# A change to a kernel

A Trainium2 kernel in Tile. Each change is traced through the code before it is run; then its result is given, and at the end why.

## The inputs

From the reference program:

~~~python
D_MODEL = 2048
BATCH = 1
SEQ = 512
DEPTH = 1
CTX_LEN = 256
GRID_W = 64
N_DIR = 2
MIX_WIDTH = D_MODEL
GLA_HEADS = 4
GLA_WIDTH = MIX_WIDTH // 2
GLA_DV = GLA_WIDTH // GLA_HEADS
GLA_DK = GLA_DV // 2
GLA_LR = 16
GLA_NORMALIZER = 16.0
MLSTM_HEADS = 4
MLSTM_WIDTH = MIX_WIDTH - GLA_WIDTH
MLSTM_DV = MLSTM_WIDTH // MLSTM_HEADS
MLSTM_DK = MLSTM_DV // 2
CHUNK = 64
D_FF = 128 * ((8 * D_MODEL // 3 + 127) // 128)
CONV_K = 3
EPS = 1e-6
PROJ_SIZES = (GLA_HEADS * GLA_DK, GLA_HEADS * GLA_DK, GLA_WIDTH, GLA_WIDTH, GLA_LR,
              MLSTM_HEADS * MLSTM_DK, MLSTM_HEADS * MLSTM_DK, MLSTM_WIDTH, MLSTM_WIDTH,
              N_DIR * 2 * MLSTM_HEADS)
PROJ_WIDTH = sum(PROJ_SIZES)
PROJ_SPLITS = tuple(int(s) for s in np.cumsum(PROJ_SIZES)[:-1])
kernel_name = 'hymba_gla_mlstm_convffn_prefix_block'
_drawn_inputs = setup_inputs
def setup_inputs(seed: int = 0) -> dict:
    key = jax.random.key(seed)
    ks = jax.random.split(key, 20)
    f32 = jnp.float32
    L = DEPTH
    def nrm(k, shape, s):
        return jax.random.normal(k, shape, f32) * s
    gate_base = jnp.array([0.0, 3.0], f32)[None, None, :, None]
    return {
        'x': nrm(ks[0], (BATCH, SEQ, D_MODEL), 1.0),
        'c': nrm(ks[1], (BATCH, D_MODEL), 1.0),
        'ctx': nrm(ks[2], (BATCH, CTX_LEN, D_MODEL), 1.0),
        'c_ctx': nrm(ks[3], (D_MODEL,), 1.0),
        'w_mod': nrm(ks[4], (L, D_MODEL, 6 * D_MODEL), D_MODEL ** -0.5),
        'b_mod': nrm(ks[5], (L, 6 * D_MODEL), 0.01),
        'g_norm1': 1.0 + nrm(ks[6], (L, D_MODEL), 0.05),
        'g_norm2': 1.0 + nrm(ks[7], (L, D_MODEL), 0.05),
        'w_in': nrm(ks[8], (L, D_MODEL, PROJ_WIDTH), D_MODEL ** -0.5),
        'gla_w_lr': nrm(ks[9], (L, N_DIR, GLA_LR, GLA_HEADS * GLA_DK), GLA_LR ** -0.5),
        'gla_b_lr': nrm(ks[10], (L, N_DIR, GLA_HEADS * GLA_DK), 0.1),
        'mlstm_b_gate': gate_base + nrm(ks[11], (L, N_DIR, 2, MLSTM_HEADS), 0.1),
        'gla_g_norm': 1.0 + nrm(ks[12], (L, GLA_DV), 0.05),
        'mlstm_g_norm': 1.0 + nrm(ks[13], (L, MLSTM_DV), 0.05),
        'w_out': nrm(ks[14], (L, MIX_WIDTH, D_MODEL), MIX_WIDTH ** -0.5),
        'w_up': nrm(ks[15], (L, D_MODEL, 2 * D_FF), D_MODEL ** -0.5),
        'conv_w': nrm(ks[16], (L, CONV_K, CONV_K, D_FF), 1.0 / CONV_K),
        'conv_b': nrm(ks[17], (L, D_FF), 0.01),
        'w_down': nrm(ks[18], (L, D_FF, D_MODEL), D_FF ** -0.5),
        'g_final': 1.0 + nrm(ks[19], (D_MODEL,), 0.05),
    }
def setup_inputs(seed=0):
    import zlib
    import numpy as np
    out = dict(_drawn_inputs(seed))
    spreads = {}
    factors = {'b_mod': 2.802,
     'gla_b_lr': 2.848,
     'gla_g_norm': 3.113,
     'mlstm_g_norm': 4.485,
     'conv_b': 21.515}
    for name, (base, spread) in spreads.items():
        noise = np.random.default_rng([zlib.crc32(name.encode()), seed]).standard_normal(out[name].shape)
        drawn = base * np.exp(spread * noise) if base else spread * noise
        out[name] = __import__('jax').numpy.asarray(drawn.astype(out[name].dtype))
    for name, factor in factors.items():
        out[name] = (out[name] * factor).astype(out[name].dtype)
    return out
~~~

## The kernel

This version passes the check below. Parts that the changes do not touch are left out, as marked.

~~~python
from contextlib import ExitStack, nullcontext
import numpy as np
import concourse.bacc as bacc
import concourse.bass as bass
import concourse.tile as tile
from concourse import mybir
from concourse._compat import with_exitstack
from concourse.bass_utils import run_bass_kernel_spmd
F32 = mybir.dt.float32
F32R = mybir.dt.float32r
U8 = mybir.dt.uint8
AF = mybir.ActivationFunctionType
ALU = mybir.AluOpType
PSUM = bass.MemoryType.PSUM
P = 128
D = 2048
KT = D // P
KP = KT // 2
T = 512
TJ = T // P
TC = 256
CJ = TC // P
H = 4
DK = 128
DV = 256
ROWS, GW = 8, 64
FF = 5504
NF = FF // P
EPS = 1e-6
SCALE = DK ** -0.5
DECAY = 1.0 / 16.0
LEVELS = [1, 2, 4, 8, 16, 32, 64]
QUADS = [4] * 10 + [3]
GROUPS = [[0, 1], [2, 3], [4, 5], [6, 7], [8, 9, 10]]
GLA_COLS = {"q": 0, "k": 512, "v": 1024, "g": 2048, "lr": 3072}
ML_COLS = {"q": 3088, "k": 3600, "v": 4112, "g": 5136, "lr": 6160}
C_ID, C_LS, C_US, C_SEG = (P * i for i in range(4))
C_SA = C_SEG + T
C_ONE = C_SA + 32
C_END = C_ONE + 1
def constants():
    c = np.zeros((P, C_END), np.float32)
    i = np.arange(P)
    c[:, C_ID : C_ID + P] = np.eye(P)
    c[:, C_LS : C_LS + P] = i[:, None] > i[None, :]
    c[:, C_US : C_US + P] = i[:, None] < i[None, :]
    c[:, C_SEG : C_SEG + T] = np.arange(T) % P > 0
    c[:, C_SA : C_SA + 32] = i[:, None] % 32 == np.arange(32)[None, :]
    c[:, C_ONE] = 1.0
    return c
def masks():
    m = np.zeros((P, len(LEVELS), P), np.float32)
    a, z = np.arange(P)[:, None], np.arange(P)[None, :]
    for n, b in enumerate(LEVELS):
        m[:, n, :] = (a // (2 * b) == z // (2 * b)) & (a // b != z // b)
    return m
@with_exitstack
def block_kernel(ctx: ExitStack, tc: tile.TileContext, a: dict, out: bass.AP):
    nc = tc.nc
    V, S, G, PE = nc.vector, nc.scalar, nc.gpsimd, nc.tensor
    def pool(stack, name, bufs=1, space=None):
        if space is None:
            return stack.enter_context(tc.tile_pool(name=name, bufs=bufs))
        return stack.enter_context(tc.tile_pool(name=name, bufs=bufs, space=space))
    def sub(o, x, y):
        V.tensor_tensor(out=o, in0=x, in1=y, op=ALU.subtract)
    def mul(o, x, y):
        V.tensor_tensor(out=o, in0=x, in1=y, op=ALU.mult)
    def add(o, x, y):
        V.tensor_tensor(out=o, in0=x, in1=y, op=ALU.add)
    def split(hi, lo, x):
        S.copy(hi, x)
        sub(lo, x, hi.bitcast(F32))
    pinned = [False]
    def mm(*args, **kw):
        ins = PE.matmul(*args, **kw)
        if pinned[0]:
            tc.keep_in_program_order(ins)
    def mm3(o, ah, al, bh, bl, start, stop, **kw):
        mm(o, ah, bh, start=start, stop=False, **kw)
        mm(o, ah, bl, start=False, stop=False, **kw)
        mm(o, al, bh, start=False, stop=stop, **kw)
    keep = pool(ctx, "keep")
    cst = keep.tile([P, C_END], F32, name="cst")
    cols = keep.tile([P, 148], F32, name="cols")
    msk = keep.tile([P, len(LEVELS), P], U8, name="msk")
    csil = keep.tile([P, KT], F32, name="csil")
    modc = {n: keep.tile([P, KT], F32, name=f"mod{n}") for n in (2, 3, 4, 5)}
    wraw = pool(ctx, "wraw", 4)
    whi = pool(ctx, "whi", 2)
    wlo = pool(ctx, "wlo", 2)
    actp = pool(ctx, "actp")
    yp = pool(ctx, "yp")
    psA = pool(ctx, "psA", 6, PSUM)
    psB = pool(ctx, "psB", 2, PSUM)
    def cc(off, n=P, p=P):
        return cst[0:p, off : off + n]
    ident = cc(C_ID)
    ones = cst[:, C_ONE : C_ONE + 1].to_broadcast([P, P])
    gn1, gn2, gnf, gnh = cols[:, 0:16], cols[:, 16:32], cols[:, 128:144], cols[:, 144:148]
    bmod = cols[:, 32:128]
    def acc(name, shape=(P, T)):
        return psA.tile(list(shape), F32, name=name, tag="acc")
    def psb(name, shape=(P, T)):
        return psB.tile(list(shape), F32, name=name, tag="psb")
    def ytile(k, name, shape=(P, T)):
        return yp.tile(list(shape), F32, name=name, tag=f"y{k}")
    def acttile(k, part, name):
        return actp.tile([P, T], F32R, name=name, tag=f"a{part}{k}")
    def rsqrt(v, t, o):
        S.activation(t, v, AF.Ln)
        S.activation(o, t, AF.Exp, scale=-0.5)
        mul(t, o, o)
        mul(t, t, v)
        V.tensor_scalar(out=t, in0=t, scalar1=-0.5, scalar2=1.5, op0=ALU.mult, op1=ALU.add)
        mul(o, o, t)
    def mean_eps(v, ps, n):
        V.tensor_scalar(out=v, in0=ps, scalar1=1.0 / n, scalar2=EPS, op0=ALU.mult, op1=ALU.add)
    fillers = []
    loads, rate = [0], [3]
    def load_split(src, name, n=2, w=512):
        raw = wraw.tile([P, n, w], F32, name=f"raw_{name}", tag="raw")
        hi = whi.tile([P, n, w], F32R, name=f"hi_{name}", tag="hi")
        lo = wlo.tile([P, n, w], F32R, name=f"lo_{name}", tag="lo")
        nc.sync.dma_start(raw, src)
        with tc.high_priority():
            split(hi, lo, raw)
        loads[0] += 1
        for _ in range(rate[0] + (loads[0] % 4 == 0)):
            if fillers:
                fillers.pop(0)()
        return hi, lo
    def unit(src, name, xh, xl, n=4):
        accs = [acc(f"{name}_{i}") for i in range(n)]
        for kp in range(KP):
            wh, wl = load_split(src[kp], f"{name}_{kp}", w=P * n)
            for i in range(n):
                for kk in range(2):
                    k = 2 * kp + kk
                    mm3(accs[i], wh[:, kk, P * i : P * i + P], wl[:, kk, P * i : P * i + P],
                        xh[k], xl[k], k == 0, k == KT - 1)
        return accs
    def mod_load(region, n):
        raws = []
        for q in range(4):
            raws.append((wraw if q == 3 else mraw).tile([P, 4, 256], F32, name=f"raw_m{region}_{n}_{q}", tag="raw"))
            nc.sync.dma_start(raws[q], a["w_mod1"][8 * region + n, q])
        return raws
    def mod_rows(region, n, raws):
        bank = psb(f"ps_m{region}_{n}")
        ps = bank[:, 0:256]
        for q in range(4):
            for g in range(4):
                mm(ps[32 * g : 32 * g + 32, :], cact[:, 4 * q + g, :], raws[q][:, g, :],
                   start=(q == 0), stop=(q == 3), skip_group_check=True)
        rows = tmp.tile([P, 256], F32, name=f"rows_m{region}_{n}", tag="rows")
        with tc.high_priority():
            S.copy(rows, ps)
        return bank, rows
    def mod_cols(region, n, bank, rows):
        pc = bank[:, 256:260].rearrange("p (b c) -> p b c", c=2)
        for b in range(2):
            mm(pc[:, b, :], rows[:, P * b : P * b + P], cc(C_SA, 2), start=True, stop=True)
        with tc.high_priority():
            for b in range(2):
                k = 2 * n + b
                if region == 1:
                    V.tensor_scalar(out=scol[:, k, :], in0=pc[:, b, :], scalar1=bp1[:, k : k + 1],
                                    scalar2=gn1[:, k : k + 1], op0=ALU.add, op1=ALU.mult)
                else:
                    V.tensor_scalar(out=shcol[:, k, :], in0=pc[:, b, :], scalar1=bmod[:, k : k + 1],
                                    scalar2=None, op0=ALU.add)
    def mod_chunk(region, n, k, parts):
        name = f"m{region}_{n}_{k}"
        raw = mod_tile("raw", k, name)
        nc.sync.dma_start(raw, a["w_mod2"][region - 2, n, k])
        if k == 0:
            parts += [mod_tile("sum", i, name) for i in range(2)]
        dv, po = parts
        c = csil[:, k : k + 1]
        with tc.high_priority():
            if k == 0:
                V.tensor_scalar(out=dv, in0=raw, scalar1=c, scalar2=None, op0=ALU.mult)
            elif k == 1:
                S.activation(po, raw, AF.Copy, scale=c)
            elif k % 2 == 0:
                V.scalar_tensor_tensor(out=dv, in0=raw, scalar=c, in1=dv, op0=ALU.mult, op1=ALU.add)
            else:
                S.activation(raw, raw, AF.Copy, scale=c)
                G.tensor_tensor(out=po, in0=po, in1=raw, op=ALU.add)
        if k == KT - 1:
            G.tensor_tensor(out=po, in0=po, in1=dv, op=ALU.add)
    def mod_end(region, n, parts):
        po = parts[1]
        ps = psb(f"mc{region}_{n}", (P, 4))
        for i in range(4):
            tc.keep_in_program_order(PE.matmul(ps[:, i : i + 1], po[:, P * i : P * i + P], cst[:, C_ONE : C_ONE + 1],
                                               start=True, stop=True))
        o = modc[region][:, 4 * n : 4 * n + 4]
        add(o, ps, bmod[:, 16 * region + 4 * n : 16 * region + 4 * n + 4])
        if region == 4:
            V.scalar_tensor_tensor(out=o, in0=o, scalar=1.0, in1=gn2[:, 4 * n : 4 * n + 4], op0=ALU.add, op1=ALU.mult)
    def mod_fillers(regions, lag):
        steps = []
        for region in regions:
            for n in range(4):
                parts = []
                for k in range(KT):
                    steps.append(lambda r=region, n=n, k=k, p=parts: mod_chunk(r, n, k, p))
                steps.append(lambda r=region, n=n, p=parts: mod_end(r, n, p))
        if lag == 0:
            for i in range(len(steps) - 1, 0, -1):
                if i % (KT + 1) == KT:
                    steps[i:i] = [lambda: None] * 10
        else:
            for i in range(KT, len(steps) - 1, KT + 1):
                end = steps.pop(i)
                steps.insert(i + lag, end)
        return steps
    def project_chunk(kp, wh, wl, o, g, first=0, last=KT - 1):
        ks = list(enumerate((2 * kp, 2 * kp + 1)))
        if g < 2:
            c = slice(P * g, P * g + P)
            for kk, k in ks:
                mm3(o, wh[:, kk, c], wl[:, kk, c], hx[0][k], hx[1][k], k == first, k == last)
        elif g < 4:
            for b in range(2):
                js = slice(P * (2 * g - 4 + b), P * (2 * g - 3 + b))
                for kk, k in ks:
                    mm3(o[:, b, :], hx[0][k][:, js], hx[1][k][:, js], wh[:, kk, 256:], wl[:, kk, 256:],
                        k == first and b == 0, k == last, skip_group_check=True)
        else:
            js = slice(P * (g - 4), P * (g - 3))
            for kk, k in ks:
                mm3(o, hc[0][k][:, js], hc[1][k][:, js], wh[:, kk, P:], wl[:, kk, P:], k == first, k == last)
    BANKS = [(P, T)] * 2 + [(P, 2, DV)] * 2 + [(P, DK + DV)] * 2
    def project(h):
        banks = [acc(f"a{h}_{g}", BANKS[g]) for g in range(6)]
        for kp in range(KP):
            wh, wl = load_split(a["w_heads"][h, kp], f"h{h}_{kp}")
            for g in range(6):
                project_chunk(kp, wh, wl, banks[g], g)
        return banks
    def early_group(kp, g, w, sums):
        ps = psb(f"a1_{kp}_{g}", BANKS[g])
        project_chunk(kp, *w, ps, g, 2 * kp, 2 * kp + 1)
        o = old = sums[g]
        if g < 4 and kp in (0, EARLY):
            pl, tag = (actp, f"ah{KT - 4 + g}") if kp == 0 else (yp, f"y{4 + g}")
            o = sums[g] = pl.tile(list(BANKS[g]), F32, name=f"e{kp}_{g}", tag=tag)
        scale = SCALE if g == 0 else 1.0
        with tc.high_priority():
            if kp == 0:
                S.activation(o, ps, AF.Copy, scale=scale)
            else:
                return V.scalar_tensor_tensor(out=o, in0=ps, scalar=scale, in1=old, op0=ALU.mult, op1=ALU.add).ins
    def project_first():
        banks = [acc(f"a0_{g}", BANKS[g]) for g in range(6)]
        sums = [None] * 4 + [early[:, j, :] for j in range(CJ)]
        for r in (1, 0):
            mod_cols(r, 0, *mod_rows(r, 0, mod_load(r, 0)))
        with tc.high_priority():
            modulate(0)
        w1 = load_split(a["w_heads"][1, 0], "h1_0")
        raws = {1: mod_load(1, 1), 0: mod_load(0, 1)}
        for kp in range(KP):
            for g in range(6):
                if kp == 0 and g == 2:
                    rows = mod_rows(1, 1, raws[1])
                if g == 5 and kp + 1 < KP:
                    rows = mod_rows(0, kp + 1, raws[0])
                ins = early_group(kp, g, w1, sums)
                if g == 2:
                    with tc.issue_after(ins) if kp else nullcontext():
                        w0 = load_split(a["w_heads"][0, kp], f"h0_{kp}")
                    if kp + 2 < KP:
                        raws[1] = mod_load(1, kp + 2)
                    if kp == 0:
                        mod_cols(1, 1, *rows)
            if kp + 1 < KP:
                mod_cols(0, kp + 1, *rows)
                modulate(kp + 1)
            for g in range(6):
                if g == 3 and kp + 2 < KP:
                    rows = mod_rows(1, kp + 2, raws[1])
                project_chunk(kp, *w0, banks[g], g)
                if g == 2 and kp + 1 < KP:
                    w1 = load_split(a["w_heads"][1, kp + 1], f"h1_{kp + 1}")
                    if kp + 2 < KP:
                        raws[0] = mod_load(0, kp + 2)
                if g == 3 and kp + 2 < KP:
                    mod_cols(1, kp + 2, *rows)
        return banks, sums
    st_h = ExitStack()
    states = pool(st_h, "states")
    glr = states.tile([48, T + TC], F32, name="glr")
    acol = states.tile([P, 2, CJ + TJ, H], F32, name="acol")
    thr = states.tile([P, 2, TJ, H], F32, name="thr")
    gccol = states.tile([P, 2, H], F32, name="gccol")
    wc = states.tile([P, 2, CJ, H], F32, name="wc")
    negg = states.tile([36, T], F32, name="negg")
    bg = states.tile([36, 2], F32, name="bg")
    st_hc = ExitStack()
    hcp = pool(st_hc, "hcp")
    hx = ([], [])
    hc = ([], [])
    EARLY = 4
    early = hcp.tile([P, CJ, DK + DV], F32, name="early")
    st_0 = ExitStack()
    xp = pool(st_0, "xp")
    tmp = pool(st_0, "tmp0", 2)
    mraw = pool(st_0, "mraw", 4)
    wsm = xp.tile([P, KT, 32], F32, name="wsm")
    cact = xp.tile([P, KT, 32], F32, name="cact")
    cv = xp.tile([P, 32], F32, name="cv")
    ce = xp.tile([P, 32], F32, name="ce")
    bp1 = xp.tile([P, KT], F32, name="bp1")
    scol = xp.tile([P, KT, 2], F32, name="scol")
    shcol = xp.tile([P, KT, 2], F32, name="shcol")
    ssum = xp.tile([P, T + TC], F32, name="ssum")
    nc.sync.dma_start(cv, a["cvec"])
    xl, xc = [], []
    for k in range(KT):
        xl.append(ytile(k, f"xl{k}"))
        xc.append(actp.tile([P, TC], F32, name=f"xc{k}", tag=f"al{k}"))
        nc.sync.dma_start(xl[k], a["xT"][k])
        nc.sync.dma_start(xc[k], a["ctxT"][k])
    nc.sync.dma_start(cst, a["consts"])
    nc.sync.dma_start(cols, a["cols"])
    S.preload_act_table_set("natural_log_exp_and_others")
    S.activation(ce, cv, AF.Exp, scale=-1.0)
    V.tensor_scalar(out=ce, in0=ce, scalar1=1.0, scalar2=None, op0=ALU.add)
    V.reciprocal(out=ce, in_=ce)
    V.memset(cact, 0.0)
    mul(csil, cv[:, 0:16], ce[:, 0:16])
    V.tensor_copy(cact[:, :, 0], csil)
    mul(cact[:, :, 1], cv[:, 16:32], ce[:, 16:32])
    for k in range(KT):
        sq = ssum if k == 0 else tmp.tile([P, T + TC], F32, name=f"sq_{k}", tag="sq")
        S.activation(sq[:, 0:T], xl[k], AF.Square)
        S.activation(sq[:, T:], xc[k], AF.Square)
        if k:
            add(ssum, ssum, sq)
    ss_l, ss_c = psb("ss_l"), psb("ss_c", (P, TC))
    PE.matmul(ss_l, ones, ssum[:, 0:T], start=True, stop=True)
    PE.matmul(ss_c, ones, ssum[:, T:], start=True, stop=True)
    V.tensor_scalar(out=bp1, in0=bmod[:, 16:32], scalar1=1.0, scalar2=None, op0=ALU.add)
    var = tmp.tile([P, T + TC], F32, name="var1", tag="sq")
    scr = tmp.tile([P, T + TC], F32, name="scr1", tag="sq")
    mean_eps(var[:, 0:T], ss_l, D)
    mean_eps(var[:, T:], ss_c, D)
    rstd = ssum
    rsqrt(var, scr, rstd)
    def modulate(n):
        for k in (2 * n, 2 * n + 1):
            mul(xc[k], xc[k], rstd[:, T:])
            mul(xl[k], xl[k], rstd[:, 0:T])
        for k in (2 * n, 2 * n + 1):
            V.tensor_scalar(out=xl[k], in0=xl[k], scalar1=scol[:, k, 0:1],
                            scalar2=shcol[:, k, 0:1], op0=ALU.mult, op1=ALU.add)
            V.tensor_scalar(out=xc[k], in0=xc[k], scalar1=scol[:, k, 1:2],
                            scalar2=shcol[:, k, 1:2], op0=ALU.mult, op1=ALU.add)
            hc[0].append(hcp.tile([P, TC], F32R, name=f"hch{k}"))
            hc[1].append(hcp.tile([P, TC], F32R, name=f"hcl{k}"))
            split(hc[0][k], hc[1][k], xc[k])
            hx[0].append(acttile(k, "h", f"hTh{k}"))
            hx[1].append(acttile(k, "l", f"hTl{k}"))
            split(hx[0][k], hx[1][k], xl[k])
    pinned[0] = True
    first, early_sums = project_first()
    pinned[0] = False
    nc.sync.dma_start(wsm, a["w_small"])
    nc.sync.dma_start(bg, a["b_gate"])
    mskf = mraw.tile([P, len(LEVELS), P], F32, name="mskf", tag="raw")
    nc.sync.dma_start(mskf, a["masks"])
    V.tensor_copy(msk, mskf)
    V.memset(glr, 1.0)
    gm = tmp.tile([P, T + TC], F32, name="gm", tag="sq")
    for c0, n, hs in ((0, T, hx), (T, TC, hc)):
        ps = psb(f"gm{c0}", (P, n))
        for k in range(KT):
            g = 32 * (k % 4)
            parts = [h[k].bitcast(F32) for h in hs]
            if hs is hx and not 4 <= k < 8:
                parts = [xl[k]]
            for i, part in enumerate(parts):
                PE.matmul(ps[g : g + 32, :], wsm[:, k, :], part, start=(k < 4 and i == 0),
                          stop=(k >= 12 and i == len(parts) - 1), skip_group_check=True)
        S.copy(gm[:, c0 : c0 + n], ps)
    for c0, n in ((0, T), (T, TC)):
        ps = psb(f"glr{c0}", (48, n))
        PE.matmul(ps[0:16, :], cc(C_SA, 16), gm[:, c0 : c0 + n], start=True, stop=True)
        PE.matmul(ps[32:48, :], cc(C_SA + 16, 16), gm[:, c0 : c0 + n], start=True, stop=True)
        V.tensor_copy(glr[0:16, c0 : c0 + n], ps[0:16, :])
        V.tensor_copy(glr[32:48, c0 : c0 + n], ps[32:48, :])
    st_0.close()
    st_2 = ExitStack()
    wk = pool(st_2, "work")
    wk2 = pool(st_2, "work2", 2)
    def wtile(name, tag, *shape):
        return wk.tile([P, *shape], F32, name=name, tag=tag)
    def evict(h, accs):
        ml = h >= H
        aq, ak, av, ac = accs[0], accs[1], accs[2:4], accs[4:6]
        qk = wtile(f"qk{h}", "qk", 2, T)
        v = wtile(f"v{h}", "v", TJ, DV + 2)
        kn = wtile(f"kn{h}", "kn", CJ, DK)
        vn = wtile(f"vn{h}", "vn", CJ, DV + 2)
        if ml:
            V.memset(v[:, :, DV:], 1.0)
            V.memset(vn[:, :, DV:], 1.0)
        with tc.high_priority():
            S.activation(qk[:, 0, :], aq, AF.Copy, scale=1.0 if ml else SCALE)
            S.activation(qk[:, 1, :], ak, AF.Copy, scale=SCALE if ml else 1.0)
# ... lines 415 to 420 left out
    def log_sigmoid(o, ps, t):
        S.activation(t, ps, AF.Abs)
        S.activation(t, t, AF.Exp, scale=-1.0)
        S.activation(t, t, AF.Ln, bias=1.0)
        V.scalar_tensor_tensor(out=o, in0=ps, scalar=0.0, in1=t, op0=ALU.min, op1=ALU.subtract)
    def finish(h, ob, ssq, yT):
        var = wtile(f"var{h}", "st1", TJ)
        scr = wtile(f"scr{h}", "st2", TJ)
        r = wtile(f"rs{h}", "st3", TJ)
        mean_eps(var, ssq, DV)
        rsqrt(var, scr, r)
        for j in range(TJ):
            V.tensor_scalar(out=ob[:, j, :], in0=ob[:, j, :], scalar1=r[:, j : j + 1], scalar2=None, op0=ALU.mult)
        for b in range(2):
            ps = psb(f"yt{h}_{b}")
            for j in range(TJ):
                PE.transpose(ps[:, P * j : P * j + P], ob[:, j, P * b : P * b + P], ident)
            g = 2 * (h // H) + b
            yT.append(ytile(2 * h + b, f"yT{2 * h + b}"))
            S.activation(yT[-1], ps, AF.Copy, scale=gnh[:, g : g + 1])
    def gla(h, pair, qk, v, kn, vn, yT):
        wlr = wk.tile([17, 2, DK], F32, name=f"wlr{h}", tag="wlr")
        nc.sync.dma_start(wlr, a["w_lr"][h])
        cla = ytile(13, f"cla{h}", (P, 2, CJ, DK))
        ct = ytile(15, f"ct{h}", (P, 2, CJ, DK))
        for d in range(2):
            ps = psb(f"cdec{h}{d}", (P, CJ, DK))
            for j in range(CJ):
                PE.matmul(ps[:, j, :], glr[0:17, T + P * j : T + P * j + P], wlr[:, d, :], start=True, stop=True)
            log_sigmoid(cla[:, d], ps, ct[:, d])
        ps = psb(f"csum{h}", (P, 2, CJ, DK))
        for d in range(2):
            tri = cc(C_LS) if d == 0 else cc(C_US)
            for j in range(CJ):
                more = j == d
                PE.matmul(ps[:, d, j, :], tri, cla[:, d, j, :], start=True, stop=not more)
                if more:
                    PE.matmul(ps[:, d, j, :], ones, cla[:, d, 1 - j, :], start=False, stop=True)
        kd = ytile(14, f"kd{h}", (P, 2, CJ, DK))
        S.activation(kd, ps, AF.Exp, scale=DECAY)
        for d in range(2):
            mul(kd[:, d], kd[:, d], kn)
        ps = psb(f"cst{h}", (P, 2, DV))
        for d in range(2):
            for j in range(CJ):
                PE.matmul(ps[:, d, :], kd[:, d, j, :], vn[:, j, 0:DV], start=(j == 0), stop=(j == CJ - 1))
        s0 = wtile(f"s0{h}", "state", 2, DV + 2)
        S.copy(s0[:, :, 0:DV], ps)
        la = wtile(f"la{h}", "la", 2, T)
        t = wtile(f"lt{h}", "tmp", 2, T)
        bt = [ytile(8 + d, f"bt{h}{d}") for d in range(2)]
        b2 = [ytile(10 + d, f"b2{h}{d}") for d in range(2)]
        seg = cc(C_SEG, T)
        for d in range(2):
            ps = psb(f"dec{h}{d}")
            PE.matmul(ps, wlr[:, d, :], glr[0:17, 0:T], start=True, stop=True)
            log_sigmoid(la[:, d], ps, t[:, d])
            o, x = bt[d], la[:, d]
            if d == 1:
                o, x = o[:, ::-1], x[:, ::-1]
            V.tensor_tensor_scan(out=o, data0=seg, data1=x, initial=0.0, op0=ALU.mult, op1=ALU.add)
        for d in range(2):
            order = list(range(TJ)) if d == 0 else list(range(TJ - 1, -1, -1))
            j = order[0]
            V.tensor_copy(b2[d][:, P * j : P * j + P], bt[d][:, P * j : P * j + P])
            for p, j in zip(order, order[1:]):
                e = P * p + P - 1 if d == 0 else P * p
                V.tensor_scalar(out=b2[d][:, P * j : P * j + P], in0=bt[d][:, P * j : P * j + P],
                                scalar1=b2[d][:, e : e + 1], scalar2=None, op0=ALU.add)
        sc = wtile(f"sc{h}", "la", 2, TJ, P)
        scd, sc1 = sc[:, 0], sc[:, 1]
        sc2 = [ytile(12 + i, f"sc2{h}{i}", (P, 2, 2 * P)) for i in range(2)]
        ps = psb(f"sd{h}", (P, TJ, P))
        for j in range(TJ):
            PE.matmul(ps[:, j, :], qk[1][:, P * j : P * j + P], qk[0][:, P * j : P * j + P], start=True, stop=True)
        V.scalar_tensor_tensor(out=scd, in0=ps, scalar=2.0, in1=ident.unsqueeze(1).to_broadcast([P, TJ, P]),
                               op0=ALU.mult, op1=ALU.mult)
        for lv, b in enumerate(LEVELS + [P, 2 * P]):
            src = bt if b < P else b2
            ex = wk2.tile([P, 2, T], F32, name=f"ex{h}_{lv}", tag="ex")
# ... lines 501 to 511 left out
            if pair:
                mul(ex, ex, pair[0])
            else:
                for i in range(2):
                    mul(ex[:, i, :], ex[:, i, :], qk[i])
            if b <= P:
                ps = psb(f"sl{h}_{lv}", (P, TJ, P))
                for i in range(TJ):
                    j = i if b < P else i ^ 1
                    PE.matmul(ps[:, i, :], ex[:, 1, P * i : P * i + P], ex[:, 0, P * j : P * j + P],
                              start=True, stop=True)
                if b < P:
                    V.copy_predicated(scd, msk[:, lv, :].unsqueeze(1).to_broadcast([P, TJ, P]), ps)
                else:
                    S.copy(sc1, ps)
            else:
                for half in range(2):
                    ps = psb(f"sl{h}_{lv}_{half}", (P, 2, 2 * P))
                    for ii in range(2):
                        i = 2 * half + ii
                        j0 = 2 * P * (1 - half)
                        PE.matmul(ps[:, ii, :], ex[:, 1, P * i : P * i + P], ex[:, 0, j0 : j0 + 2 * P],
                                  start=True, stop=True)
                    S.copy(sc2[half], ps)
        qi = wtile(f"qi{h}", "tmp", 2, T)
        for d in range(2):
            S.activation(qi[:, d, :], b2[d], AF.Exp, scale=DECAY)
        mul(qi, qi, qk[0].unsqueeze(1).to_broadcast([P, 2, T]))
        ssq = wtile(f"ssq{h}", "ssq", TJ)
        junk = wtile(f"junk{h}", "kn", DV)
        ob = wk2.tile([P, TJ, DV], F32, name=f"ob{h}", tag="ex")
        for j in range(TJ):
            po = psb(f"po{h}_{j}", (P, DV))
            js = slice(P * j, P * j + P)
            j2 = P * (j % 2)
# ... lines 547 to 550 left out
            for n, (l, r) in enumerate(parts):
                PE.matmul(po, l, r, start=(n == 0), stop=(n == len(parts) - 1))
            S.activation(junk, po, AF.Square, accum_out=ssq[:, j : j + 1])
            V.tensor_copy(ob[:, j, :], po)
        finish(h, ob, ssq, yT)
    def ml_gates():
        W = T + TC
        rows = [slice(32 * d, 32 * d + H) for d in range(2)]
        lat0, ctx0 = (TC, 0), (0, T)
        li = wk2.tile([36, W], F32, name="li", tag="ex")
        pf = wk2.tile([36, W], F32, name="pf", tag="ex")
        ab = wk.tile([36, W], F32, name="ab", tag="tmp")
        cum = wk.tile([36, W], F32, name="cum", tag="la")
# ... lines 564 to 566 left out
        for t, r in ((0, li), (1, pf)):
            for c0, n, at in ((0, T, lat0), (T, TC, ctx0)):
                ps = psb(f"pre{t}{c0}", (36, n))
                for d in range(2):
                    e = C_ID + 32 + 8 * d + 4 * t
                    PE.matmul(ps[rows[d], :], cst[32:48, e : e + H], glr[32:48, c0 : c0 + n], start=True, stop=True)
                for d in range(2):
                    V.tensor_scalar(out=r[rows[d], at[d] : at[d] + n], in0=ps[rows[d], :],
                                    scalar1=bg[rows[d], t : t + 1], scalar2=None, op0=ALU.add)
        log_sigmoid(pf, pf, ab)
        for d in range(2):
            o, x = cum[rows[d], :], pf[rows[d], :]
            if d == 1:
                o, x = o[:, ::-1], x[:, ::-1]
            V.tensor_tensor_scan(out=o, data0=x, data1=x, initial=0.0, op0=ALU.add, op1=ALU.bypass)
        sub(li, li, cum)
        gmx = pf
        for d in range(2):
            o, x = gmx[rows[d], :], li[rows[d], :]
            if d == 1:
                o, x = o[:, ::-1], x[:, ::-1]
            V.tensor_tensor_scan(out=o, data0=x, data1=x, initial=0.0, op0=ALU.max, op1=ALU.bypass)
        add(cum, cum, gmx)
        dg = wk.tile([36, H], F32, name="dg", tag="st1")
        for d in range(2):
            pa = psb(f"pa{d}", (P, CJ + 2 * TJ, H))
            e = cst[rows[d], C_ID + 32 * d : C_ID + 32 * d + H]
            for j in range(CJ + TJ):
                s = ctx0[d] + P * j if j < CJ else lat0[d] + P * (j - CJ)
                PE.transpose(pa[:, j, :], li[rows[d], s : s + P], e)
            for j in range(TJ):
                s = lat0[d] + P * j
                PE.transpose(pa[:, CJ + TJ + j, :], cum[rows[d], s : s + P], e)
            S.copy(acol[:, d], pa[:, 0 : CJ + TJ, :])
            S.activation(thr[:, d], pa[:, CJ + TJ :, :], AF.Exp, scale=-1.0)
            end = TC - 1 if d == 0 else T
            V.tensor_scalar(out=negg[rows[d], :], in0=gmx[rows[d], lat0[d] : lat0[d] + T], scalar1=-1.0,
                            scalar2=None, op0=ALU.mult)
            V.tensor_scalar(out=dg[rows[d], :], in0=e, scalar1=gmx[rows[d], end : end + 1], scalar2=None, op0=ALU.mult)
            pg = psb(f"pgc{d}", (P, H))
            PE.matmul(pg, cst[rows[d], C_ONE : C_ONE + 1].to_broadcast([H, P]), dg[rows[d], :], start=True, stop=True)
            V.tensor_copy(gccol[:, d, :], pg)
        for d in range(2):
# ... lines 610 to 612 left out
    def mlstm(h, _, qk, v, kn, vn, yT):
        hh = h - H
        q, k = qk
        kt = ytile(15, f"kt{h}", (P, 2, CJ, DK))
        for d in range(2):
            for j in range(CJ):
                V.tensor_scalar(out=kt[:, d, j, :], in0=kn[:, j, :], scalar1=wc[:, d, j, hh : hh + 1],
                                scalar2=None, op0=ALU.mult)
        c0 = wtile(f"c0{h}", "state", 2, DV + 2)
        for d in range(2):
            ps = psb(f"cst{h}{d}", (P, DV + 2))
            for j in range(CJ):
                PE.matmul(ps, kt[:, d, j, :], vn[:, j, :], start=(j == 0), stop=(j == CJ - 1))
            S.copy(c0[:, d, :], ps)
        qs = wtile(f"qs{h}", "tmp", 2, T)
        pd = []
        for d in range(2):
            rows = slice(32 * d, 32 * d + H)
            pg = psb(f"pg{h}{d}")
            PE.matmul(pg, cst[rows, C_ID + 32 * d + hh : C_ID + 32 * d + hh + 1].to_broadcast([H, P]), negg[rows, :],
                      start=True, stop=True)
            S.activation(qs[:, d, :], pg, AF.Exp, bias=gccol[:, d, hh : hh + 1])
            mul(qs[:, d, :], qs[:, d, :], q)
            ed = wk2.tile([P, 10 * P], F32, name=f"ed{h}{d}", tag="ex")
            at = 0
            spans = []
            for i in range(TJ):
                j0, j1 = (P * i, T) if d == 0 else (0, P * i + P)
                e = ed[:, at : at + j1 - j0]
                spans.append((e, j0, j1))
                at += j1 - j0
                S.activation(e, pg[:, j0:j1], AF.Exp, bias=acol[:, d, CJ + i, hh : hh + 1])
                blk = e[:, P * i - j0 : P * i - j0 + P]
                s = 1 if d == 0 else -1
                G.affine_select(out=blk, in_=blk, compare_op=ALU.is_ge, fill=0.0, base=0,
                                pattern=[[s, P]], channel_multiplier=-s)
            pd.append(spans)
        for i in range(TJ):
            ps = psb(f"s{h}{i}")
            PE.matmul(ps, k[:, P * i : P * i + P], q, start=True, stop=True)
            for d in range(2):
                e, j0, j1 = pd[d][i]
                mul(e, e, ps[:, j0:j1])
        ssq = wtile(f"ssq{h}", "ssq", TJ)
        junk = wtile(f"junk{h}", "kn", DV)
        ob = wtile(f"ob{h}", "la", TJ, DV)
        for j in range(TJ):
            for d in range(2):
                po = psb(f"po{h}_{j}{d}", (P, DV + 2))
                js = slice(P * j, P * j + P)
                PE.matmul(po, qs[:, d, js], c0[:, d, :], start=True, stop=False)
                rng = range(j + 1) if d == 0 else range(j, TJ)
                for i in rng:
                    e, j0, _ = pd[d][i]
                    PE.matmul(po, e[:, P * j - j0 : P * j - j0 + P], v[i], start=False, stop=(i == rng[-1]))
                dn = wtile(f"dn{h}_{j}{d}", f"dn{d}", 1)
                V.tensor_scalar(out=dn, in0=po[:, DV : DV + 1], scalar1=-1.0, scalar2=thr[:, d, j, hh : hh + 1],
# ... lines 670 to 696 left out
    def mod_tile(kind, i, name):
        pl, tag = (mraw2, "raw") if kind == "raw" else (accp, f"sum{i}")
        return pl.tile([P, T], F32, name=f"{kind}{i}_{name}", tag=tag)
    fillers += mod_fillers((2, 3, 4), 6)
    for g in range(4):
        accs = unit(a["w_gates"][g], f"ga{g}", *hx)
        for i in range(4):
            k = 4 * g + i
            sg = gp.tile([P, T], F32, name=f"sg{k}", tag="sg")
# ... lines 706 to 716 left out
    def residual(k, ps, gate, sl=slice(0, T)):
        xx = x2[k][:, sl]
        V.scalar_tensor_tensor(out=xx, in0=ps, scalar=gate[:, k : k + 1], in1=xx, op0=ALU.mult, op1=ALU.add)
    def square(k, sums, pl, tag, sl=slice(0, T)):
        n = sl.stop - sl.start
        first = not sums
        sq = pl.tile([P, n], F32, name=f"sq{tag}{k}", tag=f"{tag}s" if first else f"{tag}{k}" if k >= KT - 2 else tag)
        S.activation(sq, x2[k][:, sl], AF.Square)
        if first or k >= KT - 2:
            sums.append(sq)
        else:
            add(sums[0], sums[0], sq)
    def token_rstd(sums, pl, name, n=T):
        nj = n // P
        ps = psb(f"ps_{name}", (P, nj))
# ... lines 732 to 735 left out
        var, scr, r = (pl.tile([P, nj], F32, name=f"{t}_{name}", tag=t) for t in ("rs1", "rs2", "rs3"))
# ... lines 737 to 753 left out
    with tc.high_priority():
        for k in range(KT):
            t = gp.tile([P, T], F32, name=f"h2_{k}", tag="h2")
# ... lines 757 to 767 left out
    cwt = fp.tile([P, NF, 9], F32, name="cwt")
    cbt = fp.tile([P, NF], F32, name="cbt")
    nc.sync.dma_start(cwt, a["conv_w"])
    nc.sync.dma_start(cbt, a["conv_b"])
    pads = [fp.tile([P, ROWS + 2, GW + 2], F32, name=f"pad{i}") for i in range(4)]
# ... lines 773 to 775 left out
    def mod_tile(kind, i, name):
        tag = f"g{'hl'[i % 2]}{8 + i // 2 % 2 if kind == 'raw' else 10}"
        return fp.tile([P, T], F32, name=f"{kind}{i}_{name}", tag=tag)
    fillers += [lambda: None] * 28 + mod_fillers((5,), 0)
    rate[0] = 4
    def up_gate(q):
        accs = unit(a["w_up4"][2 * q] if q < 10 else a["w_up3"][0], f"ug{q}", *h2, n=QUADS[q])
        convs = []
        for i, ps in enumerate(accs):
# ... lines 785 to 787 left out
            t = tp.tile([P, T], F32, name=f"cv{f}", tag="cv")
# ... lines 789 to 799 left out
    def up_val(q, convs):
        accs = unit(a["w_up4"][2 * q + 1] if q < 10 else a["w_up3"][1], f"uv{q}", *h2, n=QUADS[q])
        for i, ps in enumerate(accs):
            f = 4 * q + i
            with tc.high_priority():
                mul(convs[i], convs[i], ps)
                gh = fp.tile([P, T], F32R, name=f"gh{f}", tag=f"gh{f % 8 if q < 10 else 8 + i}")
                gl = fp.tile([P, T], F32R, name=f"gl{f}", tag=f"gl{f % 8 if q < 10 else 8 + i}")
                split(gh, gl, convs[i])
            gs[f] = (gh, gl)
    def fspan(qs):
        return [f for q in qs for f in range(4 * q, 4 * q + QUADS[q])]
    def down_block(fs, blk):
        accs = [acc(f"dn{fs[0]}_{blk}_{i}") for i in range(4)]
        for p in range(0, len(fs), 2):
            pair = fs[p : p + 2]
            wh, wl = load_split(a["w_down"][blk][:, pair[0] : pair[0] + len(pair), :], f"d{pair[0]}_{blk}", n=len(pair))
            for i in range(4):
                for ff, f in enumerate(pair):
                    mm3(accs[i], wh[:, ff, P * i : P * i + P], wl[:, ff, P * i : P * i + P],
                        gs[f][0], gs[f][1], f == fs[0], f == fs[-1])
        with tc.high_priority():
            for i in range(4):
                residual(4 * blk + i, accs[i], modc[5])
# ... lines 824 to 843 left out
    for n, f in enumerate(fs):
        raw = wraw.tile([P, T], F32, name=f"raw_dl{f}", tag="raw")
# ... lines 846 to 850 left out
    for hf, sl in enumerate(halves):
# ... lines 852 to 859 left out
        with tc.high_priority():
# ... lines 861 to 864 left out
            r3s = fp.tile([P, T // 2], F32, name=f"r3s{hf}", tag=f"r3s{hf}")
            S.copy(r3s, r3)
            for k in range(0, KT, 2):
                o = actp.tile([P, 2, T // 2], F32, name=f"o{hf}_{k}", tag=f"a{'hl'[hf]}{11 + k // 4}" if k % 4 else f"a{'lh'[hf]}{11 + k // 4}")
# ... lines 869 to 880 left out
    def col(v):
        return v.reshape(-1, P).T
    def blocks(w, n):
        return w.reshape(-1, 2, P, n).transpose(0, 2, 1, 3)
# ... lines 885 to 898 left out
    for cols in (GLA_COLS, ML_COLS):
# ... lines 900 to 920 left out
def build(nc, arrays):
    ins = {k: nc.dram_tensor(f"in_{k}", v.shape, mybir.dt.from_np(v.dtype), kind="ExternalInput").ap()
           for k, v in arrays.items()}
    out = nc.dram_tensor("out_0", (KT, P, T), F32, kind="ExternalOutput").ap()
    with tile.TileContext(nc) as tc:
        block_kernel(tc, ins, out)
def kernel(**inputs):
    arrays = arrange(**{k: np.asarray(v) for k, v in inputs.items()})
    nc = bacc.Bacc("TRN2", target_bir_lowering=False, num_devices=1)
    build(nc, arrays)
    r = run_bass_kernel_spmd(nc, [{f"in_{k}": v for k, v in arrays.items()}], core_ids=[0])
    return r.results[0]["out_0"].reshape(D, T).T.reshape(1, T, D)
~~~

## The check

Each version is built for the chip and then run in the instruction-level simulator with its race detector on. The run must end, and the outputs must be finite and agree with the reference within bounds. A version can fail by a data race, a semaphore race, a deadlock, NaN or inf, wrong values, a read of memory that it has not written, or a refusal by the build. The simulator fills memory that was never written with NaN and refuses most reads of bytes that still belong to an earlier tile. Tile gives a tile its slot at its first write; tiles of one tag take their slots in the order in which the code first writes them, while other ready work may be reordered; a deadlock over slots is found when the kernel is built.

## Change 1, to the kernel above

~~~diff
--- before.py
+++ after.py
@@ -257,29 +257,49 @@
     def project_first():
         banks = [acc(f"a0_{g}", BANKS[g]) for g in range(6)]
         sums = [None] * 4 + [early[:, j, :] for j in range(CJ)]
+        stream_rstd(xl, rl, "l", T)
         for r in (1, 0):
             mod_cols(r, 0, *mod_rows(r, 0, mod_load(r, 0)))
-        with tc.high_priority():
-            modulate(0)
-        w1 = load_split(a["w_heads"][1, 0], "h1_0")
-        raws = {1: mod_load(1, 1), 0: mod_load(0, 1)}
-        for kp in range(KP):
+        w1, w0 = (load_split(a["w_heads"][h, 0], f"h{h}_0") for h in (1, 0))
+        for k in range(KT):
+            nc.sync.dma_start(xc[k], a["ctxT"][k])
+        nc.sync.dma_start(cst[:, 0:C_SA], a["consts"][:, 0:C_SA])
+        raws = {r: mod_load(r, 1) for r in (1, 0)}
+        with tc.high_priority():
+            modulate(0, "x")
+        for g in range(4):
+            early_group(0, g, w1, sums)
+        for g in range(4):
+            project_chunk(0, *w0, banks[g], g)
+        stream_rstd(xc, rc, "c", TC)
+        modulate(0, "c")
+        rows = mod_rows(1, 1, raws[1])
+        early_group(0, 4, w1, sums)
+        mod_cols(1, 1, *rows)
+        rows = mod_rows(0, 1, raws[0])
+        early_group(0, 5, w1, sums)
+        mod_cols(0, 1, *rows)
+        modulate(1, "xc")
+        w1 = load_split(a["w_heads"][1, 1], f"h1_1")
+        for r in (1, 0):
+            raws[r] = mod_load(r, 2)
+        project_chunk(0, *w0, banks[4], 4)
+        rows = mod_rows(1, 2, raws[1])
+        project_chunk(0, *w0, banks[5], 5)
+        mod_cols(1, 2, *rows)
+        for kp in range(1, KP):
             for g in range(6):
-                if kp == 0 and g == 2:
-                    rows = mod_rows(1, 1, raws[1])
                 if g == 5 and kp + 1 < KP:
                     rows = mod_rows(0, kp + 1, raws[0])
                 ins = early_group(kp, g, w1, sums)
                 if g == 2:
-                    with tc.issue_after(ins) if kp else nullcontext():
+                    with tc.issue_after(ins):
                         w0 = load_split(a["w_heads"][0, kp], f"h0_{kp}")
                     if kp + 2 < KP:
                         raws[1] = mod_load(1, kp + 2)
-                    if kp == 0:
-                        mod_cols(1, 1, *rows)
             if kp + 1 < KP:
                 mod_cols(0, kp + 1, *rows)
-                modulate(kp + 1)
+                modulate(kp + 1, "xc")
             for g in range(6):
                 if g == 3 and kp + 2 < KP:
                     rows = mod_rows(1, kp + 2, raws[1])
@@ -317,16 +337,15 @@
     bp1 = xp.tile([P, KT], F32, name="bp1")
     scol = xp.tile([P, KT, 2], F32, name="scol")
     shcol = xp.tile([P, KT, 2], F32, name="shcol")
-    ssum = xp.tile([P, T + TC], F32, name="ssum")
+    rstd = xp.tile([P, T + TC], F32, name="rstd")
     nc.sync.dma_start(cv, a["cvec"])
-    xl, xc = [], []
+    nc.sync.dma_start(cst[:, C_SA:], a["consts"][:, C_SA:])
+    nc.sync.dma_start(cols, a["cols"])
+    xl = [ytile(k, f"xl{k}") for k in range(KT)]
+    xcp = [actp.tile([P, 2, TC], F32, name=f"xc{j}", tag=f"al{KT // 2 + j}") for j in range(KT // 2)]
+    xc = [xcp[k // 2][:, k % 2, :] for k in range(KT)]
     for k in range(KT):
-        xl.append(ytile(k, f"xl{k}"))
-        xc.append(actp.tile([P, TC], F32, name=f"xc{k}", tag=f"al{k}"))
         nc.sync.dma_start(xl[k], a["xT"][k])
-        nc.sync.dma_start(xc[k], a["ctxT"][k])
-    nc.sync.dma_start(cst, a["consts"])
-    nc.sync.dma_start(cols, a["cols"])
     S.preload_act_table_set("natural_log_exp_and_others")
     S.activation(ce, cv, AF.Exp, scale=-1.0)
     V.tensor_scalar(out=ce, in0=ce, scalar1=1.0, scalar2=None, op0=ALU.add)
@@ -335,37 +354,39 @@
     mul(csil, cv[:, 0:16], ce[:, 0:16])
     V.tensor_copy(cact[:, :, 0], csil)
     mul(cact[:, :, 1], cv[:, 16:32], ce[:, 16:32])
-    for k in range(KT):
-        sq = ssum if k == 0 else tmp.tile([P, T + TC], F32, name=f"sq_{k}", tag="sq")
-        S.activation(sq[:, 0:T], xl[k], AF.Square)
-        S.activation(sq[:, T:], xc[k], AF.Square)
-        if k:
-            add(ssum, ssum, sq)
-    ss_l, ss_c = psb("ss_l"), psb("ss_c", (P, TC))
-    PE.matmul(ss_l, ones, ssum[:, 0:T], start=True, stop=True)
-    PE.matmul(ss_c, ones, ssum[:, T:], start=True, stop=True)
     V.tensor_scalar(out=bp1, in0=bmod[:, 16:32], scalar1=1.0, scalar2=None, op0=ALU.add)
-    var = tmp.tile([P, T + TC], F32, name="var1", tag="sq")
-    scr = tmp.tile([P, T + TC], F32, name="scr1", tag="sq")
-    mean_eps(var[:, 0:T], ss_l, D)
-    mean_eps(var[:, T:], ss_c, D)
-    rstd = ssum
-    rsqrt(var, scr, rstd)
-    def modulate(n):
+    def stream_rstd(xs, o, name, n):
+        for k in range(KT):
+            sq = o if k == 0 else tmp.tile([P, n], F32, name=f"sq_{name}{k}", tag="sq")
+            S.activation(sq, xs[k], AF.Square)
+            if k:
+                add(o, o, sq)
+        ps = psb(f"ss_{name}", (P, n))
+        mm(ps, ones, o, start=True, stop=True)
+        var = tmp.tile([P, n], F32, name=f"var_{name}", tag="sq")
+        scr = tmp.tile([P, n], F32, name=f"scr_{name}", tag="sq")
+        mean_eps(var, ps, D)
+        rsqrt(var, scr, o)
+    rl, rc = rstd[:, 0:T], rstd[:, T:]
+    def modulate(n, streams):
         for k in (2 * n, 2 * n + 1):
-            mul(xc[k], xc[k], rstd[:, T:])
-            mul(xl[k], xl[k], rstd[:, 0:T])
+            if "x" in streams:
+                mul(xl[k], xl[k], rl)
+            if "c" in streams:
+                mul(xc[k], xc[k], rc)
         for k in (2 * n, 2 * n + 1):
-            V.tensor_scalar(out=xl[k], in0=xl[k], scalar1=scol[:, k, 0:1],
-                            scalar2=shcol[:, k, 0:1], op0=ALU.mult, op1=ALU.add)
-            V.tensor_scalar(out=xc[k], in0=xc[k], scalar1=scol[:, k, 1:2],
-                            scalar2=shcol[:, k, 1:2], op0=ALU.mult, op1=ALU.add)
-            hc[0].append(hcp.tile([P, TC], F32R, name=f"hch{k}"))
-            hc[1].append(hcp.tile([P, TC], F32R, name=f"hcl{k}"))
-            split(hc[0][k], hc[1][k], xc[k])
-            hx[0].append(acttile(k, "h", f"hTh{k}"))
-            hx[1].append(acttile(k, "l", f"hTl{k}"))
-            split(hx[0][k], hx[1][k], xl[k])
+            if "x" in streams:
+                V.tensor_scalar(out=xl[k], in0=xl[k], scalar1=scol[:, k, 0:1],
+                                scalar2=shcol[:, k, 0:1], op0=ALU.mult, op1=ALU.add)
+                hx[0].append(acttile(k, "h", f"hTh{k}"))
+                hx[1].append(acttile(k, "l", f"hTl{k}"))
+                split(hx[0][k], hx[1][k], xl[k])
+            if "c" in streams:
+                V.tensor_scalar(out=xc[k], in0=xc[k], scalar1=scol[:, k, 1:2],
+                                scalar2=shcol[:, k, 1:2], op0=ALU.mult, op1=ALU.add)
+                hc[0].append(hcp.tile([P, TC], F32R, name=f"hch{k}"))
+                hc[1].append(hcp.tile([P, TC], F32R, name=f"hcl{k}"))
+                split(hc[0][k], hc[1][k], xc[k])
     pinned[0] = True
     first, early_sums = project_first()
     pinned[0] = False
~~~

### Trace

1. The hunks, in order.
- `project_first` head: adds `stream_rstd(xl, rl, "l", T)` (tag `sq`, one `psb` bank). It loads `w1` and `w0` together (`whi`/`wlo`, 2 slots each). The `xc` DMAs and the `cst[:, 0:C_SA]` DMA move here.
- kp = 0 is unrolled: groups 0 to 3 on the latent stream, then the context norm, then groups 4 and 5. `modulate` takes a stream string. The loop starts at 1.
- Setup: `ssum` becomes `rstd`. `cst` is loaded in two pieces. `xc` becomes halves of eight `[P, 2, TC]` tiles under tags `al8` to `al15`.
- The joint norm is replaced by `stream_rstd`, and `modulate` is split by stream, latent first.

2. Names and closures. `project_first` reads `stream_rstd`, `rl`, `rc` and `modulate`, all bound later in the function. The call `first, early_sums = project_first()` stands after all of them, so each name exists. `ssum` has no printed reader left. `nullcontext` is merely unused.

3. Constants. C_SA = 3*128 + 512 = 896 and C_END = 929. The first DMA covers columns 896 to 928. Before the second DMA, `ones` reads column 928 (C_ONE = 896 + 32), and `mod_cols` reads `cc(C_SA, 2)`, columns 896 and 897. Both lie in the first piece. `bmod` and `gn1` come from `cols`, loaded before the `bp1` op. `ident`, `C_LS` and `C_SEG` are read only after `project_first`, where columns 0 to 895 have been written.

4. The norm of each stream. At k = 0 `sq = o`, so Square writes `rl` or `rc` whole. k = 1 writes `sq_l1` and adds it; k = 15 does likewise. `mm(ps, ones, o)` has a [P, P] fp32 stationary broadcast and 512 or 256 columns, at most one bank. `rsqrt(var, scr, o)` then overwrites `o` after the matmul read it. Tile tracks that WAR dependency. The Vector reads of `ps` take a single PSUM input. The arithmetic per column is the same as before. Tag `sq` still has its largest tile in `gm`, [P, 768], so the pool does not grow. With two slots, `var_l` takes that of `sq_l14` and `scr_l` that of `sq_l15`, both read by earlier adds.

5. PSUM order in `psB` (2 slots): ss_l, m1_0, m0_0, a1_0_0 to a1_0_3, ss_c, m1_1, a1_0_4, m0_1, a1_0_5, m1_2, then a1_1_0 and on. The longest hold is m1_1, from `mod_rows(1, 1)` to `mod_cols(1, 1)`; only a1_0_4 comes between and it fits the other slot. m0_1 likewise spans a1_0_5. m1_2 spans `project_chunk(0, *w0, banks[5], 5)`, which writes an `acc` bank. No point needs three, and the pinned matmul order agrees with this list. The accumulation flags of `banks[2]` and `banks[3]` are untouched: only b = 0 at k = 0 starts. Delaying banks 4 and 5 leaves their own starts first in their own banks.

6. Weight slots. `whi`: h1_0 and h0_0 fill both. h1_1 is loaded after `early_group(0, 5, w1, sums)`, the last reader of h1_0. h0_1 is loaded at kp = 1, g = 2, after `project_chunk(0, *w0, banks[5], 5)`, the last reader of h0_0. `wraw` order: m1_0, m0_0, h1_0, h0_0, m1_1, m0_1, h1_1, m1_2, m0_2, h0_1, m1_3. When h0_1 needs a slot, at most h1_1, m1_2 and m0_2 are ahead, and h1_1 is freed by its split.

7. `mraw` (4 slots, three quarters per load). m1_1 takes three and m0_1 q0 the fourth; q1 and q2 wait for `mod_rows(1, 1)`. Could a DMA waiting on the SP queue block something that row pass needs? Its matmuls stand behind ss_c, which needs the sixteen `xc` DMAs, and those are written before `mod_load(r, 1)`. m0_2 q1 waits for `mod_rows(1, 2)`, whose own loads are earlier. m1_3 q1 waits for `mod_rows(0, 2)` at kp = 1, g = 5, and h0_1 is already ahead of it. No cycle appears.

8. Which n each row pass serves. At kp = 1 the loop reads `raws[0]`, filled by `mod_load(0, 2)`, for `mod_rows(0, 2)`. `scol` for k = 4, 5 was written by `mod_cols(1, 2)`, so `modulate(2, "xc")` has both operands. `raws[1]` is then m1_3 and is used at g = 3 of the project half. kp = 6 still makes region 0 of n = 7, and region 1 of n = 7 came at kp = 5. `early_group` returns an instruction for every kp >= 1, so `issue_after(ins)` never receives None.

9. List indices. `hx` is appended for k = 0, 1 by `modulate(0, "x")` and `hc` by `modulate(0, "c")`; both grow in k order afterwards. Groups 0 to 3 read only `hx`; groups 4 and 5 read `hc` after `modulate(0, "c")`. Each stream is scaled once by its rstd and once by its columns.

10. Slots of `al8` to `al15` (`actp`, 1 buffer). `xcp[j]` holds xc[2j] and xc[2j+1] and must be released before hTl{8+j} is written. j = 0: hTl8 comes in `modulate(4)`, its xc in `modulate(0)`. j = 3: hTl11 in `modulate(5)`, xc6 and xc7 in `modulate(3)`. j = 6: hTl14 in `modulate(7)`, xc12 and xc13 in `modulate(6)`.

11. j = 7 is different. hTl15 and xc14/xc15 all fall in `modulate(7, "xc")`. In the second loop at k = 15 the code writes `split(hx[0][k], hx[1][k], xl[k])` first, and only then scales and splits `xc[15]`. Is this a cycle over slots? The `sub` into hTl15 waits for the release of `xcp[7]`, which waits for the Vector scaling of xc[15], the Scalar copy into hch15 and the `sub` into hcl15. Those need `scol`, `shcol` and the earlier `mul` by `rc`, plus the untagged one-off tiles hch15 and hcl15. None reads hTl15. None is pinned, since `keep_in_program_order` is applied only to matmuls here, and the next pinned matmuls come after all of `modulate(7)`. The three instructions are therefore ready work that may be placed ahead of the blocked `sub`; code order inverts, yet the dependency graph has no cycle. It would fail only if ready Vector work could not pass a write that lacks its slot.

12. Other tags. `ah12` to `ah15` hold the early sums from kp = 0 to the kp = 4 update, and hTh12 is written in `modulate(6)` at kp = 5. `y4` to `y7` are retaken at kp = 4, after xl4 to xl7 were split, and `gm` uses the hi and lo parts for 4 <= k < 8. Both are as in the old schedule. hTl0 to hTl7 now find empty slots. Bytes per tag stay at 2 KiB, so space does not rise.

13. Engine legality. New access patterns are a [P, 256] half of an SBUF tile and column slices of `rstd`, all starting at partition 0 and stepping one row in dim 0. The Trainium skill's page on VectorE warns of two SBUF inputs in different quadrants; all start in quadrant 0. The two Vector inputs in the norm are both SBUF. The left-out bodies (`evict`, `gla` in part) come after this phase.

14. Weighing. The riskiest new access is the write of hTl15 into the slot of `xcp[7]`, ahead in code of xc[15]'s last uses. It is closed by `split(hc[0][k], hc[1][k], xc[k])` depending on nothing in hTl15, so it can be issued first. Every other slot, bank and index count closes. The forecast is a pass, with a slot deadlock in the build as the leading alternative.

Verdict before the run: it passes the check (chance of passing: 77 in 100).

### Result

The version passed the check.

## Why change 1 passed

A near version deadlocked:

~~~text
DeadlockException: Deadlock detected!
Tile hTl0_352 (needed by I-354, InstTensorTensor from kernel.py::66) is waiting for a slot of tag 'al0' of pool 'actp' (bufs=1); all of that tag's slots are held by xc0_137.
Tile hTl1_357 (needed by I-359, InstTensorTensor from kernel.py::66) is waiting for a slot of tag 'al1' of pool 'actp' (bufs=1); all of that tag's slots are held by xc1_138.
Tile raw_m0_1_1_342 (needed by I-343, InstDMACopy from kernel.py::147) is waiting for a slot of tag 'raw' of pool 'mraw' (bufs=4); all of that tag's slots are held by raw_m0_1_0_340, raw_m1_1_0_332, raw_m1_1_1_334, raw_m1_1_2_336.
[cut]
~~~

From that version to this one:

~~~diff
--- before.py
+++ after.py
@@ -343,5 +343,6 @@
     nc.sync.dma_start(cols, a["cols"])
     xl = [ytile(k, f"xl{k}") for k in range(KT)]
-    xc = [actp.tile([P, TC], F32, name=f"xc{k}", tag=f"al{k}") for k in range(KT)]
+    xcp = [actp.tile([P, 2, TC], F32, name=f"xc{j}", tag=f"al{KT // 2 + j}") for j in range(KT // 2)]
+    xc = [xcp[k // 2][:, k % 2, :] for k in range(KT)]
     for k in range(KT):
         nc.sync.dma_start(xl[k], a["xT"][k])
~~~

The place most easily broken is `modulate(0, "x")`, which writes hTl0 and hTl1 while every context tile is still live. The context tiles are last read in `modulate(0, "c")` and later. That work needs `rc`, hence `mm(ps, ones, o)` of `stream_rstd(xc, rc, "c", TC)`. With `pinned[0] = True` this matmul stands behind the matmuls of `early_group(0, g, w1, sums)`, whose `mm3` reads hTl0.

The near version put `xc{k}` on `al{k}` with one slot. So hTl0 waited for xc0, xc0 for the context norm, and the norm for matmuls that need hTl0. Its message names tag 'al0' held by xc0_137 and 'al1' by xc1_138. The 'mraw' line is likely a consequence: raw_m0_1_1 waits for quarters whose readers are pinned later still.

Here `tag=f"al{KT // 2 + j}"` moves the pairs to al8 to al15, leaving al0 to al7 empty. hTl8 is first written in `modulate(4, "xc")`, long after xc0 and xc1 were split. The tightest pair is xcp[7]: hTl15 and xc15 meet in `modulate(7, "xc")`, and xc15's uses need neither hTl15 nor a later pinned matmul.

The deciding rule, that a slot is freed only after its holder's last use, comes from the code and the message.

On a chip. No chip run of this version is shown, and a pass in the simulator leaves that open.

The trace in hindsight. Steps 10 to 12 decide it. The protection that the near version lacks gets one clause in step 12, "hTl0 to hTl7 now find empty slots"; the cycle through the pinned context-norm matmul is never traced, and step 14 ranks xcp[7] as the riskiest access instead. Step 11's condition, that ready Vector work may pass a write lacking its slot, is settled for the build by the pass. Recounts hold: tags al8 to al15, three `mraw` quarters of m1_1 plus m0_1 q0 filling four slots (the message lists exactly these), and 2 KiB per tag. No step rests on left-out lines.

To carry over. When a stream's processing is moved behind pinned matmuls of another stream, check for each one-slot tag that the old holder's last use does not depend on a matmul that reads the tile waiting for that slot.
